# A change to a kernel

A Trainium2 kernel in Tile for eight cores. Each change is traced through the code before it is run; then its result is given, and at the end why.

## The inputs

From the reference program:

~~~python
D_MODEL = 1024
BATCH = 1
SEQ = 1024
DEPTH = 1
N_META = 16
D_MIX = D_MODEL
D_ATTN = D_MIX // 2
D_CONV = D_MIX - D_ATTN
ATTN_HEADS = 4
HEAD_DIM = D_ATTN // (2 * ATTN_HEADS)
V_HEAD_DIM = 2 * HEAD_DIM
ROPE_DIM = HEAD_DIM // 4
ROPE_THETA = 500000.0
CONV_WIDTH = 31
D_FF = 4 * D_MODEL
Q_BLOCK = 128
EPS = 1e-6
N_Q_COLS = ATTN_HEADS * 2 * HEAD_DIM
N_K_COLS = ATTN_HEADS * 2 * HEAD_DIM
N_V_COLS = ATTN_HEADS * V_HEAD_DIM
N_C_COLS = 2 * D_CONV
D_IN = N_Q_COLS + N_K_COLS + N_V_COLS + N_C_COLS
kernel_name = "hymba_diffattn_conformer_hybrid"
_drawn_inputs = setup_float32
def setup_float32(seed: int = 0) -> dict:
    key = jax.random.key(0)
    ks = jax.random.split(key, 20)
    f = jnp.float32
    n = lambda k, shape, s: (jax.random.normal(k, shape, f) * s).astype(f)
    return {
        "x": n(ks[0], (BATCH, SEQ, D_MODEL), 1.0),
        "meta_tokens": n(ks[1], (N_META, D_MODEL), 1.0),
        "norm1_gain": 1.0 + n(ks[2], (DEPTH, D_MODEL), 0.02),
        "w_in": n(ks[3], (DEPTH, D_MODEL, D_IN), D_MODEL ** -0.5),
        "q_norm_gain": 1.0 + n(ks[4], (DEPTH, HEAD_DIM), 0.02),
        "k_norm_gain": 1.0 + n(ks[5], (DEPTH, HEAD_DIM), 0.02),
        "lambda_q1": n(ks[6], (DEPTH, HEAD_DIM), 0.1),
        "lambda_k1": n(ks[7], (DEPTH, HEAD_DIM), 0.1),
        "lambda_q2": n(ks[8], (DEPTH, HEAD_DIM), 0.1),
        "lambda_k2": n(ks[9], (DEPTH, HEAD_DIM), 0.1),
        "subln_gain": 1.0 + n(ks[10], (DEPTH, V_HEAD_DIM), 0.02),
        "conv_w": n(ks[11], (DEPTH, CONV_WIDTH, D_CONV), CONV_WIDTH ** -0.5),
        "conv_b": n(ks[12], (DEPTH, D_CONV), 0.02),
        "conv_ln_gain": 1.0 + n(ks[13], (DEPTH, D_CONV), 0.02),
        "conv_ln_bias": n(ks[14], (DEPTH, D_CONV), 0.02),
        "w_out": n(ks[15], (DEPTH, D_MIX, D_MODEL), D_MIX ** -0.5),
        "norm2_gain": 1.0 + n(ks[16], (DEPTH, D_MODEL), 0.02),
        "w_up": n(ks[17], (DEPTH, D_MODEL, D_FF), D_MODEL ** -0.5),
        "w_down": n(ks[18], (DEPTH, D_FF, D_MODEL), D_FF ** -0.5),
    }
def setup_float32(seed=0):
    import zlib
    import numpy as np
    out = dict(_drawn_inputs(seed))
    spreads = {}
    factors = {'norm1_gain': 2.851,
     'q_norm_gain': 6.126,
     'k_norm_gain': 5.251,
     'lambda_q1': 4.294,
     'lambda_k2': 8.0,
     'subln_gain': 5.054,
     'conv_b': 4.123,
     'conv_ln_gain': 6.486,
     'conv_ln_bias': 7.658,
     'norm2_gain': 3.51}
    for name, (base, spread) in spreads.items():
        noise = np.random.default_rng([zlib.crc32(name.encode()), seed]).standard_normal(out[name].shape)
        drawn = base * np.exp(spread * noise) if base else spread * noise
        out[name] = __import__('jax').numpy.asarray(drawn.astype(out[name].dtype))
    for name, factor in factors.items():
        out[name] = (out[name] * factor).astype(out[name].dtype)
    return out
def setup_inputs():
    return {k: jnp.asarray(v).astype(jnp.bfloat16) for k, v in setup_float32(0).items()}
~~~

## The kernel

This version passes the check below.

~~~python
import contextlib
import numpy as np
from concourse import bass, mybir
from concourse.libnrt import PhysicalAddress, get_dma_mask_from_physical, logical_to_physical_core_id
from concourse.masks import make_identity
AF = mybir.ActivationFunctionType
ALU = mybir.AluOpType
AX = mybir.AxisListType
BF = mybir.dt.bfloat16
F32 = mybir.dt.float32
CORES = ("core_a", "core_b", "hbm")
GROUPS = [list(range(8))]
EPS = 1e-6
NM = 16
LAM_INIT = 0.2
PIECES = ((0, 320), (320, 320), (640, 256), (896, 128))
def input_shard_spec():
    return {
        "x": (None, CORES, None),
        "conv_w": (None, None, CORES),
        "conv_b": (None, CORES),
        "w_up": (None, None, "hbm"),
        "w_down": (None, "hbm", None),
    }
def tables():
    inv = (500000.0 ** (-np.arange(0, 16, 2, dtype=np.float32) / 16.0)).astype(np.float32)
    q = np.arange(128)
    tok = 4 * (q % 32) + q // 32
    pos = np.stack([NM + 128 * t + tok for t in range(8)] + [q], axis=1).astype(np.float32)
    ang = (pos[:, :, None] * inv[None, None, :]).astype(np.float32)
    c, s = np.cos(ang), np.sin(ang)
    rope = np.stack([np.concatenate([c, c], -1), np.concatenate([-s, s], -1)], axis=1).reshape(128, 288)
    mask = np.where(tok[None, :] <= tok[:, None], 0.0, -1e30)
    return rope.astype(np.float32), mask.astype(np.float32)
def kernel(tc, ins, outs):
    nc = tc.nc
    out = outs[0]
    with contextlib.ExitStack() as outer:
        keep = outer.enter_context(tc.sbuf_pool(name="keep", bufs=1))
        work = outer.enter_context(tc.sbuf_pool(name="work", bufs=3))
        wide = outer.enter_context(tc.sbuf_pool(name="wide", bufs=2))
        pb = outer.enter_context(tc.psum_pool(name="pb", bufs=4))
        ptp = outer.enter_context(tc.psum_pool(name="ptp", bufs=2))
        pms = outer.enter_context(tc.psum_pool(name="pms", bufs=1))
        def otile(shape, dt=F32):
            return pms.tile(shape, dt, name="po", tag="po")
        def qtile(shape, dt=F32):
            return pms.tile(shape, dt, name="pq", tag="pq")
        def big(shape, dt=F32):
            return pb.tile(shape, dt, name="big", tag="big")
        xa = [keep.tile([128, 8, 2, 128], BF, name=f"xa{j}") for j in range(4)]
        crecv = keep.tile([128, 8, 64], BF, name="crecv")
        orecv = keep.tile([128, 8, 128], BF, name="orecv")
        h2P = keep.tile([128, 8, 128], BF, name="h2P")
        precv = [keep.tile([128, n], BF, name=f"precv{i}") for i, (_, n) in enumerate(PIECES)]
        alls = [keep.tile([128, 8, n], BF, name=f"all{i}") for i, (_, n) in enumerate(PIECES)]
        shared = [t[:] for t in (*xa, crecv, orecv, h2P, *precv, *alls)]
        cc = outer.enter_context(tc.collective(replica_groups=GROUPS, shared_outs=shared, sems=len(shared)))
        sem = dict(zip(["x0", "x1", "x2", "x3", "c", "o", "h", "p0", "p1", "p2", "p3", "f0", "f1", "f2", "f3"], cc.sems))
        outer.enter_context(tc.manual_schedule())
        nc.scalar.preload_act_table_set("natural_log_exp_and_others")
        xp = keep.tile([128, 1024], BF, name="xp")
        nc.sync.dma_start(out=xp[:], in_=ins["x"][0].rearrange("(j p) d -> p j d", p=4))
        n1 = keep.tile([8, 128], BF, name="n1")
        nc.scalar.dma_start(out=n1[:], in_=ins["norm1_gain"].rearrange("o (c p) -> (o c) p", p=128))
        pid = nc.sync.partition_id()
        w = keep.tile([128, 8, 384], BF, name="w")
        wi = ins["w_in"][0].rearrange("(k p) f -> p k f", p=128)
        head = nc.sync.snap((pid // 2) * 128)
        own = nc.sync.snap(pid * 64)
        for lo, n, src in ((0, 64, own), (64, 64, own + 512), (128, 128, head + 1024), (256, 64, own + 1536), (320, 64, own + 2048)):
            nc.sync.dma_start(out=w[:, :, lo:lo + n], in_=wi[:, :, bass.ds(src, n)])
        rope_np, mask_np = tables()
        tab = keep.tile([128, 2, 9, 16], F32, name="tab")
        nc.sync.dma_start(out=tab[:].rearrange("p a t f -> p (a t f)"), in_=nc.inline_tensor(rope_np, name="rope_table")[:])
        xm = keep.tile([NM, 1024], BF, name="xm")
        nc.scalar.dma_start(out=xm[:], in_=ins["meta_tokens"][:, :])
        ident = keep.tile([128, 128], BF, name="ident")
        make_identity(nc, ident[:])
        cw = keep.tile([32, 64], BF, name="cw")
        nc.gpsimd.dma_start(out=cw[0:31, :], in_=ins["conv_w"][0])
        nc.gpsimd.dma_start(out=cw[31:32, :], in_=ins["conv_b"][:, :])
        anti = keep.tile([32, 32], BF, name="anti")
        nc.gpsimd.memset(anti[:], 0.0)
        nc.gpsimd.affine_select(out=anti[:, 0:31], in_=anti[:, 0:31], compare_op=ALU.not_equal, fill=1.0,
                                base=-30, pattern=[[1, 31]], channel_multiplier=1)
        nc.gpsimd.affine_select(out=anti[:, 31:32], in_=anti[:, 31:32], compare_op=ALU.not_equal, fill=1.0,
                                base=-31, pattern=[[1, 1]], channel_multiplier=1)
        grow = keep.tile([128, 2, 64], BF, name="grow")
        nc.gpsimd.dma_start(out=grow[:, 0, :], in_=ins["q_norm_gain"][:, :].to_broadcast([128, 64]))
        nc.gpsimd.dma_start(out=grow[:, 1, :], in_=ins["k_norm_gain"][:, :].to_broadcast([128, 64]))
        vec = keep.tile([32, 128], BF, name="vec")
        nc.gpsimd.memset(vec[:], 0.0)
        heat = keep.tile([128, 512], BF, name="heat")
        nc.vector.memset(heat[:], 0.0)
        eps = keep.tile([128, 1], F32, name="eps")
        nc.vector.memset(eps[:], EPS)
        hT = keep.tile([128, 2, 8 + 4 + 256], BF, name="hT")
        nc.vector.memset(hT[:, :, 0:8], 0.0)
        W2 = keep.tile([128, 2, 36], BF, name="W2")
        nc.vector.memset(W2[:], 0.0)
        V = keep.tile([128, 9, 128], BF, name="V")
        nc.vector.memset(V[:, 8, :], 0.0)
        identF = keep.tile([128, 128], F32, name="identF")
        nc.vector.tensor_copy(identF[:], ident[:])
        dc = keep.tile([128, 32], BF, name="dc")
        maskp = keep.tile([NM, 4], BF, name="maskp")
        gsel = keep.tile([NM, 4], BF, name="gsel")
        with nc.allow_low_precision("sums of one nonzero 0/1 entry"):
            nc.vector.tensor_reduce(dc[:], ident[:].rearrange("q (p c) -> q c p", p=4), axis=AX.X, op=ALU.add)
            nc.vector.tensor_reduce(maskp[:], ident[0:NM, 0:NM].rearrange("q (j p) -> q p j", p=4), axis=AX.X, op=ALU.add)
            nc.vector.tensor_reduce(gsel[:], ident[0:NM, 0:NM].rearrange("q (j p) -> q j p", p=4), axis=AX.X, op=ALU.add)
        Ps = [keep.tile([128, 1024 + 128], BF, name=f"P{i}") for i in range(3)]
        for P in Ps:
            nc.gpsimd.memset(P[:], 0.0)
        def warm(n, after=None):
            dummy = qtile([128, 512])
            for _ in range(n):
                nc.tensor.matmul(dummy[:], heat[:, 0:128] if after is None else after, heat[:], start=True, stop=True)
        wo = keep.tile([128, 8, 1024], BF, name="wo")
        wu = keep.tile([128, 8, 2048], BF, name="wu")
        wd = keep.tile([128, 16, 1024], BF, name="wd")
        wo_d = ins["w_out"][0].rearrange("(c p) d -> p c d", p=128)
        wu_d = ins["w_up"][0].rearrange("(c p) f -> p c f", p=128)
        wd_d = ins["w_down"][0].rearrange("(c p) d -> p c d", p=128)
        qk = keep.tile([128, 9, 2, 128], BF, name="qk")
        osend = keep.tile([128, 8, 128], BF, name="osend")
        csend = keep.tile([128, 8, 64], BF, name="csend")
        gT = keep.tile([128, 32], F32, name="gT")
        T = keep.tile([128, 2, 36, 32], BF, name="T")
        cb = keep.tile([128, 2], F32, name="cb")
        nlam = keep.tile([128, 1], F32, name="nlam")
        xT = keep.tile([128, 8, 128], BF, name="xT")
        xmT = keep.tile([128, 8, NM], BF, name="xmT")
        junk = qk[:, 0:4].rearrange("q t a b -> q (t a b)")
        ss = keep.tile([128, 4], F32, name="ss")
        nc.scalar.activation(junk[:, 0:512], xp[:, 0:512], AF.Square, accum_out=ss[:, 0:1])
        nc.vector.scalar_tensor_tensor(junk[:, 512:], xp[:, 512:], 1.0, xp[:, 512:], op0=ALU.mult, op1=ALU.mult, accum_out=ss[:, 1:2])
        nc.vector.tensor_add(ss[:, 2:3], ss[:, 0:1], ss[:, 1:2])
        nc.scalar.activation(ss[:, 3:4], ss[:, 2:3], AF.Ln, scale=1.0 / 1024, bias=eps[:])
        rx = keep.tile([128, 1], F32, name="rx")
        nc.scalar.activation(rx[:], ss[:, 3:4], AF.Exp, scale=-0.5)
        warm(6)
        pv = qtile([128, 8], BF)
        nc.tensor.transpose(pv[:], n1[:], ident[0:8, 0:8])
        nc.vector.tensor_copy(gT[:, 0:8], pv[:])
        aT = [keep.tile([128, 16, 128], BF, name=f"aT{i}") for i in range(2)]
        xn = aT[0][:].rearrange("p f q -> p (f q)").bitcast(F32)
        incs = []
        for j in range(4):
            lo = 256 * j
            if j % 2:
                nc.scalar.activation(xn[:, lo:lo + 256], xp[:, lo:lo + 256], AF.Copy, scale=rx[:])
            else:
                nc.vector.tensor_scalar_mul(xn[:, lo:lo + 256], xp[:, lo:lo + 256], rx[:])
        for j in range(4):
            lo = 256 * j
            pxt = ptp.tile([128, 2, 128], F32, name="pt", tag="pt")
            for c in range(2):
                nc.tensor.transpose(pxt[:, c, :], xn[:, lo + 128 * c:lo + 128 * (c + 1)], identF[:])
            nc.scalar.activation(xT[:, 2 * j + 1, :], pxt[:, 1, :], AF.Copy, scale=gT[:, 2 * j + 1:2 * j + 2])
            nc.vector.tensor_scalar_mul(xT[:, 2 * j, :], pxt[:, 0, :], gT[:, 2 * j:2 * j + 1])
            incs.append(cc.remote_dma_broadcast_einops(xa[j][:], xT[:, 2 * j:2 * j + 2, :], remote_sem=sem[f"x{j}"],
                                                       repeat="R p c f -> S p R c f"))
        for j in range(4):
            cc.wait_inc(sem[f"x{j}"], incs[j], acquire=[xa[j][:]])
        nc.gpsimd.tensor_copy(wo[:, 0:1, 0:1], xa[3][:, 0, 0, 0:1].unsqueeze(1))
        warm(2)
        ssm = keep.tile([NM, 3], F32, name="ssm")
        nc.scalar.activation(junk[:NM, :], xm[:], AF.Square, accum_out=ssm[:, 0:1])
        nc.scalar.activation(ssm[:, 1:2], ssm[:, 0:1], AF.Ln, scale=1.0 / 1024, bias=eps[:NM])
        nc.scalar.activation(ssm[:, 2:3], ssm[:, 1:2], AF.Exp, scale=-0.5)
        xmn = aT[1][0:NM].rearrange("p f q -> p (f q)").bitcast(F32)
        nc.scalar.activation(xmn, xm[:], AF.Copy, scale=ssm[:, 2:3])
        cwr = keep.tile([32, 2, 4, 32], BF, name="cwr")
        nc.vector.tensor_copy(cwr[:], cw[:].rearrange("k (g c) -> k g c", g=2).unsqueeze(2).to_broadcast([32, 2, 4, 32]))
        pu = ptp.tile([128, 2, 32], F32, name="pt", tag="pt")
        for g in range(2):
            nc.tensor.matmul(pu[:, g, :], cwr[:, g].rearrange("k p c -> k (p c)"), anti[:], start=True, stop=True)
        for p in range(4):
            nc.vector.tensor_copy(W2[32 * p:32 * p + 32, :, p:p + 31], pu[32 * p:32 * p + 32, :, 0:31])
        nc.vector.tensor_copy(cb[:], pu[:, :, 31])
        for g in range(2):
            nc.vector.tensor_tensor(T[:, g], W2[:, g, :].unsqueeze(2).to_broadcast([128, 36, 32]),
                                    dc[:].unsqueeze(1).to_broadcast([128, 36, 32]), op=ALU.mult)
        nc.vector.tensor_scalar_mul(grow[:, 0, :], grow[:, 0, :], 0.125)
        def proj(t):
            acc = big([128, 512])
            for c in range(8):
                nc.tensor.matmul(acc[:, 0:384], xa[c // 2][:, t, c % 2, :], w[:, c, :], start=c == 0, stop=c == 7)
            return acc
        NF = 3
        acc = {}
        acc[8] = otile([128, 384])
        for t in range(NF):
            acc[t] = big([128, 512])
        def first(cs):
            for c in cs:
                for t in range(NF):
                    nc.tensor.matmul(acc[t][:, 0:384], xa[c // 2][:, t, c % 2, :], w[:, c, :], start=c == 0, stop=c == 7)
        warm(3)
        first(range(0, 2))
        pmt = ptp.tile([128, 8, NM], F32, name="pt", tag="pt")
        for c in range(8):
            nc.tensor.transpose(pmt[:, c, :], xmn[:, 128 * c:128 * (c + 1)], identF[:NM, :NM])
        nc.vector.tensor_tensor(xmT[:], pmt[:], gT[:, 0:8].unsqueeze(2).to_broadcast([128, 8, NM]), op=ALU.mult)
        first(range(2, 4))
        for c in range(8):
            nc.tensor.matmul(acc[8][:NM, 0:384], xmT[:, c, :], w[:, c, :], start=c == 0, stop=c == 7)
        first(range(4, 8))
        acc[NF] = proj(NF)
        for c in range(0, 8, 2):
            nc.sync.dma_start(out=wo[:, c:c + 2, :], in_=wo_d[:, c:c + 2, :])
            if c == 0:
                maskf = keep.tile([128, 128], F32, name="maskf")
                nc.sync.dma_start(out=maskf[:], in_=nc.inline_tensor(mask_np, name="mask_table")[:])
        x = keep.tile([128, 1024], BF, name="x")
        nc.sync.dma_start(out=x[:], in_=ins["x"][0])
        lrow = keep.tile([128, 4, 64], BF, name="lrow")
        for i, nm in enumerate(("lambda_q1", "lambda_q2", "lambda_k1", "lambda_k2")):
            nc.sync.dma_start(out=lrow[:, i, :], in_=ins[nm][:, :].to_broadcast([128, 64]))
        nc.sync.dma_start(out=vec[8:16, :], in_=ins["norm2_gain"].rearrange("o (c p) -> (o c) p", p=128))
        nc.sync.dma_start(out=vec[16:20, :], in_=ins["conv_ln_gain"].rearrange("o (c p) -> (o c) p", p=128))
        nc.sync.dma_start(out=vec[20:24, :], in_=ins["conv_ln_bias"].rearrange("o (c p) -> (o c) p", p=128))
        nc.sync.dma_start(out=vec[24:25, :], in_=ins["subln_gain"][:, :])
        for c in range(8):
            nc.sync.dma_start(out=wu[:, c:c + 1, :], in_=wu_d[:, c:c + 1, :])
        for c in range(0, 8, 2):
            nc.sync.dma_start(out=wd[:, c:c + 2, :], in_=wd_d[:, c:c + 2, :])
        cmask = keep.tile([128, 128], BF, name="cmask")
        nc.gpsimd.tensor_copy(cmask[:], maskf[:])
        st8, state = {}, {}
        def a1(t):
            n = NM if t == 8 else 128
            ac = acc[t]
            sq = work.tile([128, 2, 64], F32, name="sq")
            s2 = work.tile([128, 2], F32, name="s2")
            e = work.tile([128, 64], F32, name="e")
            nc.scalar.activation(sq[:n].rearrange("q a d -> q (a d)"), ac[:n, 0:128], AF.Square)
            nc.scalar.activation(e[:n], ac[:n, 320:384], AF.Exp, scale=-1.0)
            nc.scalar.activation(V[:n, t, :], ac[:n, 128:256], AF.Copy)
            nc.vector.tensor_reduce(s2[:n], sq[:n], axis=AX.X, op=ALU.add)
            nc.vector.tensor_scalar(e[:n], e[:n], 1e18, 1.0, op0=ALU.min, op1=ALU.add)
            st8[t] = (n, s2, e)
        def a2(t):
            n, s2, e = st8[t]
            f = work.tile([128, 2], F32, name="f")
            lnf = work.tile([128, 2], F32, name="lnf")
            sg = work.tile([128, 64], F32, name="sg")
            nc.scalar.activation(lnf[:n], s2[:n], AF.Ln, scale=1.0 / 64, bias=eps[:n])
            nc.scalar.activation(sg[:n], e[:n], AF.Ln)
            nc.scalar.activation(f[:n], lnf[:n], AF.Exp, scale=-0.5)
            nc.scalar.activation(sg[:n], sg[:n], AF.Exp, scale=-1.0)
            st8[t] = (n, f, sg)
        def a3(t):
            n, f, sg = st8[t]
            ac = acc[t]
            y = work.tile([128, 2, 64], F32, name="y")
            for i in range(2):
                nc.vector.scalar_tensor_tensor(y[:n, i, :], ac[:n, 64 * i:64 * i + 64], f[:n, i:i + 1], grow[:n, i, :],
                                               op0=ALU.mult, op1=ALU.mult)
            h = work.tile([128, 64], BF, name="h")
            nc.vector.tensor_mul(h[:n], ac[:n, 256:320], sg[:n])
            if t < 8:
                nc.vector.transpose(hT[:, :, 12 + 32 * t:44 + 32 * t], h[:].rearrange("q (g c) -> q g c", g=2))
            t1 = work.tile([128, 2, 16], F32, name="t1")
            t2 = work.tile([128, 2, 16], F32, name="t2")
            nc.gpsimd.tensor_tensor(t1[:n], y[:n, :, 0:16], tab[:n, 0, t].unsqueeze(1).to_broadcast([n, 2, 16]), op=ALU.mult)
            nc.gpsimd.tensor_tensor(t2[:n, :, 0:8], y[:n, :, 8:16], tab[:n, 1, t, 0:8].unsqueeze(1).to_broadcast([n, 2, 8]), op=ALU.mult)
            nc.gpsimd.tensor_tensor(t2[:n, :, 8:16], y[:n, :, 0:8], tab[:n, 1, t, 8:16].unsqueeze(1).to_broadcast([n, 2, 8]), op=ALU.mult)
            nc.gpsimd.tensor_tensor(y[:n, :, 0:16], t1[:n], t2[:n], op=ALU.add)
            a = work.tile([128, 2, 2, 64], BF, name="a")
            nc.gpsimd.tensor_copy(a[:n, 0], y[:n, 0:1, :].to_broadcast([n, 2, 64]))
            nc.gpsimd.tensor_copy(a[:n, 1, 0, :], y[:n, 1, :])
            nc.gpsimd.tensor_tensor(a[:n, 1, 1, :], y[:n, 1, :], a[:n, 1, 0, :], op=ALU.subtract)
            st8[t] = (a, h)
        def meta_h():
            h = st8[8][1]
            hx = wide.tile([NM, 2, 4, 32], BF, name="hx")
            for g in range(2):
                nc.gpsimd.tensor_tensor(hx[:, g], h[:NM, 32 * g:32 * g + 32].unsqueeze(1).to_broadcast([NM, 4, 32]),
                                        maskp[:].unsqueeze(2).to_broadcast([NM, 4, 32]), op=ALU.mult)
            ph = otile([128, 2, 4])
            for g in range(2):
                nc.tensor.matmul(ph[:, g, :], hx[:, g].rearrange("q p c -> q (p c)"), gsel[:], start=True, stop=True)
            nc.vector.tensor_copy(hT[:, :, 8:12], ph[:])
        def b(t):
            n = NM if t == 8 else 128
            a = st8[t][0]
            pqk = qtile([128, 2, 128], BF)
            for i in range(1 if t == 8 else 0, 2):
                nc.tensor.transpose(pqk[:, i, :n], a[:n, i].rearrange("q b d -> q (b d)"), ident[:n, :n])
            if t == 8:
                nc.vector.tensor_copy(qk[:, 8, 1, :n], pqk[:, 1, :n])
            else:
                nc.vector.tensor_copy(qk[:, t], pqk[:])
        def scores(t):
            n = 128 * (t + 1)
            q = qk[:, t, 0, :]
            chunks = []
            for lo in range(0, n, 512):
                m = min(512, n - lo)
                s = big([128, 512])
                last = lo + m == n
                m0 = m - 128 if last else m
                if last:
                    nc.tensor.matmul(s[:, m0:m], ident[:], cmask[:], start=True, stop=False, skip_group_check=True)
                    nc.tensor.matmul(s[:, m0:m], q, qk[:, t, 1, :], start=False, stop=True, skip_group_check=True)
                if m0:
                    nc.tensor.matmul(s[:, :m0].rearrange("p (a b) -> p a b", b=128), q, qk[:, lo // 128:(lo + m0) // 128, 1, :],
                                     start=True, stop=True, skip_group_check=True)
                chunks.append([s, lo, m, m])
            if chunks[-1][2] == 512:
                s = big([128, 512])
                chunks.append([s, n, 0, 0])
            s, lo, m, _ = chunks[-1]
            nc.tensor.matmul(s[:, m:m + NM], q, qk[:, 8, 1, 0:NM], start=True, stop=True, skip_group_check=True)
            chunks[-1][3] = m + NM
            state[t] = chunks
        def maxes(t):
            chunks = state[t]
            nch = len(chunks)
            mx = work.tile([128, 4], F32, name="mx")
            for i, (s, lo, m, tot) in enumerate(chunks):
                nc.vector.tensor_reduce(mx[:, i:i + 1], s[:, :tot], axis=AX.X, op=ALU.max, negate=True)
            if nch > 1:
                nc.vector.tensor_reduce(mx[:, 3:4], mx[:, 0:nch], axis=AX.X, op=ALU.min)
                nm = mx[:, 3:4]
            else:
                nm = mx[:, 0:1]
            state[t] = (chunks, nm)
        def probs(t):
            chunks, nm = state[t]
            P = Ps[t % 3]
            l = work.tile([128, 4], F32, name="l")
            for i, (s, lo, m, tot) in enumerate(chunks):
                nc.scalar.activation(P[:, lo:lo + tot], s[:, :tot], AF.Exp, bias=nm, accum_out=l[:, i:i + 1])
            state[t] = (P, l, len(chunks))
        def trans(t):
            n = 128 * (t + 1)
            P, l, nch = state[t]
            pt = ptp.tile([128, 8, 128], BF, name="pt", tag="pt")
            for k in range(t + 1):
                nc.tensor.transpose(pt[:, k, :], P[:, 128 * k:128 * k + 128], ident[:])
            po_t = otile([128, 192])
            pmm = po_t[:, 128:192].bitcast(BF)
            nc.tensor.transpose(pmm, P[:, n:n + 128], ident[:])
            state[t] = (pt, po_t, l, nch)
        def evac(t):
            pt, po_t, l, nch = state[t]
            PT = wide.tile([128, 8, 128], BF, name="PT")
            PM = work.tile([128, 128], BF, name="PM")
            half = (t + 1) // 2
            if half:
                nc.scalar.activation(PT[:, 0:half, :], pt[:, 0:half, :], AF.Copy)
            nc.vector.tensor_copy(PM[:], po_t[:, 128:192].bitcast(BF))
            nc.vector.tensor_copy(PT[:, half:t + 1, :], pt[:, half:t + 1, :])
            rl = work.tile([128, 1], F32, name="rl")
            if nch > 1:
                nc.vector.tensor_reduce(l[:, 3:4], l[:, 0:nch], axis=AX.X, op=ALU.add)
                nc.vector.reciprocal(rl[:], l[:, 3:4])
            else:
                nc.vector.reciprocal(rl[:], l[:, 0:1])
            state[t] = (PT, PM, po_t[:, 0:128], rl)
        def pv(t):
            PT, PM, po, rl = state[t]
            for k in range(t + 1):
                nc.tensor.matmul(po, PT[:, k, :], V[:, k, :], start=k == 0, stop=False)
            nc.tensor.matmul(po, PM[:], V[:, 8, :], start=False, stop=True)
        def send(t):
            PT, PM, po, rl = state.pop(t)
            nc.scalar.activation(osend[:, t, :], po, AF.Copy, scale=rl[:])
        a1(8)
        a2(8)
        a3(8)
        for k in range(11):
            if k < 8:
                a1(k)
            if 0 <= k - 3:
                trans(k - 3)
            if 0 <= k - 2 < 8:
                scores(k - 2)
            if 0 <= k - 3:
                evac(k - 3)
            if 0 <= k - 2 < 8:
                maxes(k - 2)
            if k < 8:
                a2(k)
                a3(k)
            if k == 0:
                meta_h()
                b(8)
            if 0 <= k - 2 < 8:
                probs(k - 2)
            if 0 <= k - 3:
                pv(k - 3)
            if k == 8:
                py = big([128, 2, 256])
                for g in range(2):
                    for d in range(9):
                        nc.tensor.matmul(py[:, g, :], T[:, g, 4 * d:4 * d + 4, :].rearrange("q p c -> q (p c)"),
                                         hT[:, g, 12 - d:12 - d + 256], start=d == 0, stop=d == 8)
                Y = keep.tile([128, 8, 2, 32], BF, name="Y")
                for g in range(2):
                    nc.scalar.activation(Y[:, :, g, :], py[:, g, :].rearrange("q (t j) -> q t j", t=8), AF.Identity, bias=cb[:, g:g + 1])
                nc.vector.transpose(csend[:].rearrange("q t c -> q (t c)"), Y[:].rearrange("q t g j -> q (t g j)"))
                cinc = cc.remote_dma_broadcast_einops(crecv[:], csend[:], remote_sem=sem["c"], rearrange="R P S F -> S P R F")
                cc.wait_inc(sem["c"], cinc, acquire=[crecv[:]])
            more = {1: 4, 2: 5, 3: 6, 5: 7}
            if k in more:
                acc[more[k]] = proj(more[k])
            if 0 <= k - 1 < 8:
                b(k - 1)
            if 0 <= k - 3:
                send(k - 3)
        pv2 = qtile([128, 32], BF)
        nc.tensor.transpose(pv2[:], vec[:], ident[:32, :32])
        nc.vector.tensor_copy(gT[:, 8:32], pv2[:, 8:32])
        nc.vector.tensor_scalar_mul(gT[:, 24:25], gT[:, 24:25], 1.0 - LAM_INIT)
        lp = work.tile([128, 2, 64], F32, name="lp")
        nc.vector.tensor_mul(lp[:], lrow[:, 0:2, :], lrow[:, 2:4, :])
        ls = work.tile([128, 2], F32, name="ls")
        nc.vector.tensor_reduce(ls[:], lp[:], axis=AX.X, op=ALU.add)
        le = work.tile([128, 2], F32, name="le")
        nc.scalar.activation(le[:], ls[:], AF.Exp)
        nc.vector.tensor_sub(nlam[:], le[:, 1:2], le[:, 0:1])
        nc.vector.tensor_scalar_add(nlam[:], nlam[:], -LAM_INIT)
        mixT = keep.tile([128, 8, 128], BF, name="mixT")
        hb = keep.tile([128, 1024], BF, name="hb")
        h2T = keep.tile([128, 8, 128], BF, name="h2T")
        r2 = keep.tile([128, 1], F32, name="r2")
        cf = crecv[:].rearrange("p r c -> p (r c)")
        st = work.tile([128, 6], F32, name="st")
        mv = work.tile([128, 2], F32, name="mv")
        rc = work.tile([128, 1], F32, name="rc")
        z = keep.tile([128, 512], BF, name="z")
        nc.vector.bn_stats(st[:], cf)
        nc.vector.bn_aggr(mv[:], st[:])
        nc.scalar.activation(rc[:], mv[:, 1:2], AF.Ln, bias=eps[:])
        nc.scalar.activation(rc[:], rc[:], AF.Exp, scale=-0.5)
        nc.vector.tensor_scalar(z[:], cf, mv[:, 0:1], rc[:], op0=ALU.subtract, op1=ALU.mult)
        pz = qtile([128, 4, 128], BF)
        for c in range(4):
            nc.tensor.transpose(pz[:, c, :], z[:, 128 * c:128 * c + 128], ident[:])
        uz = keep.tile([128, 4, 128], F32, name="uz")
        ez = keep.tile([128, 4, 128], F32, name="ez")
        for c in range(4):
            nc.vector.tensor_scalar(uz[:, c, :], pz[:, c, :], gT[:, 16 + c:17 + c], gT[:, 20 + c:21 + c], op0=ALU.mult, op1=ALU.add)
        nc.scalar.activation(ez[:], uz[:], AF.Exp, scale=-1.0)
        nc.vector.tensor_scalar(ez[:], ez[:], 1e18, 1.0, op0=ALU.min, op1=ALU.add)
        nc.scalar.activation(ez[:], ez[:], AF.Ln)
        nc.scalar.activation(ez[:], ez[:], AF.Exp, scale=-1.0)
        nc.vector.tensor_mul(mixT[:, 4:8, :].rearrange("q c (j p) -> q c p j", p=4), uz[:].rearrange("q c (p j) -> q c p j", p=4),
                             ez[:].rearrange("q c (p j) -> q c p j", p=4))
        oinc = cc.remote_dma_broadcast_einops(orecv[:], osend[:], remote_sem=sem["o"], rearrange="R P S F -> S P R F")
        cc.wait_inc(sem["o"], oinc, acquire=[orecv[:]])
        nc.gpsimd.tensor_copy(wd[:, 8:9, 0:1], orecv[:, 0, 0:1].unsqueeze(1))
        for c in range(8, 16, 2):
            nc.sync.dma_start(out=wd[:, c:c + 2, :], in_=wd_d[:, c:c + 2, :])
        pho = [big([128, 512]) for _ in range(2)]
        for n in range(2):
            nc.tensor.matmul(pho[n][:], ident[:], x[:, 512 * n:512 * n + 512], start=True, stop=False)
        for c in range(4, 8):
            for n in range(2):
                nc.tensor.matmul(pho[n][:], mixT[:, c, :], wo[:, c, 512 * n:512 * n + 512], start=False, stop=False)
        ov = orecv[:].rearrange("p (h c) v -> p h c v", c=2)
        dd = keep.tile([128, 4, 128], F32, name="dd")
        dn = keep.tile([128, 4, 128], BF, name="dn")
        s4 = work.tile([128, 4], F32, name="s4")
        l4 = work.tile([128, 4], F32, name="l4")
        pd = ptp.tile([128, 4, 128], BF, name="pt", tag="pt")
        for hh in range(4):
            nc.vector.scalar_tensor_tensor(dd[:, hh, :], ov[:, hh, 1, :], nlam[:], ov[:, hh, 0, :], op0=ALU.mult, op1=ALU.add)
            nc.scalar.activation(junk[:, 128 * hh:128 * hh + 128], dd[:, hh, :], AF.Square, accum_out=s4[:, hh:hh + 1])
        for i in range(2):
            nc.scalar.activation(l4[:, 2 * i:2 * i + 2], s4[:, 2 * i:2 * i + 2], AF.Ln, scale=1.0 / 128, bias=eps[:])
            nc.scalar.activation(l4[:, 2 * i:2 * i + 2], l4[:, 2 * i:2 * i + 2], AF.Exp, scale=-0.5)
            for hh in range(2 * i, 2 * i + 2):
                nc.vector.tensor_scalar_mul(dn[:, hh, :], dd[:, hh, :], l4[:, hh:hh + 1])
                nc.tensor.transpose(pd[:, hh, :], dn[:, hh, :], ident[:])
        warm(2, dn[:, 3, :])
        for c in range(4):
            src = pd[:, c, :].rearrange("q (p j) -> q p j", p=4)
            dst = mixT[:, c, :].rearrange("q (j p) -> q p j", p=4)
            if c % 2:
                nc.scalar.activation(dst, src, AF.Copy, scale=gT[:, 24:25])
            else:
                nc.vector.tensor_scalar_mul(dst, src, gT[:, 24:25])
        for n in range(2):
            for c in range(4):
                nc.tensor.matmul(pho[n][:], mixT[:, c, :], wo[:, c, 512 * n:512 * n + 512], start=False, stop=c == 3)
        for n in range(2):
            lo = 512 * n
            nc.vector.tensor_copy(hb[:, lo:lo + 256], pho[n][:, 0:256])
            nc.scalar.activation(hb[:, lo + 256:lo + 512], pho[n][:, 256:512], AF.Copy)
        for n in range(4):
            pt8 = ptp.tile([128, 2, 128], BF, name="pt", tag="pt")
            for i in range(2):
                c = 2 * n + i
                nc.tensor.transpose(pt8[:, i, :], hb[:, 128 * c:128 * c + 128], ident[:])
            nc.vector.tensor_scalar_mul(h2T[:, 2 * n, :], pt8[:, 0, :], gT[:, 8 + 2 * n:9 + 2 * n])
            nc.scalar.activation(h2T[:, 2 * n + 1, :], pt8[:, 1, :], AF.Copy, scale=gT[:, 9 + 2 * n:10 + 2 * n])
        def pair_send(dst, src, s):
            for arm in tc.SwitchCoreId([mybir.EngineType.Pool]):
                peer = logical_to_physical_core_id(arm.logical ^ 1, arm.node_id_4)
                pa = PhysicalAddress.from_phys(peer)
                mask = get_dma_mask_from_physical(arm.pa.phys, peer)
                assert mask == 0xFFFF
                cc.remote_dma(dst, src, remote_sem=s, dma_engine_mask=mask, pid=pa.pnc, routing_id=pa.rid)
        pair_send(h2P[:], h2T[:], sem["h"])
        cc.wait_inc(sem["h"], 16, acquire=[h2P[:]])
        sh = work.tile([128, 2], F32, name="sh")
        nc.scalar.activation(junk, hb[:], AF.Square, accum_out=sh[:, 0:1])
        nc.vector.tensor_scalar(sh[:, 1:2], sh[:, 0:1], 1.0 / 1024, EPS, op0=ALU.mult, op1=ALU.add)
        nc.vector.reciprocal(r2[:], sh[:, 1:2])
        part, fin = xp, x
        for who, src in ((0, h2T), (1, h2P)):
            for q in range(4):
                u = big([128, 4, 128])
                for f in range(4):
                    for c in range(8):
                        nc.tensor.matmul(u[:, f, :], wu[:, c, (4 * q + f) * 128:(4 * q + f + 1) * 128], src[:, c, :], start=c == 0, stop=c == 7)
                ru = wide.tile([128, 4, 128], F32, name="ru")
                nc.scalar.activation(ru[:], u[:], AF.Relu)
                nc.vector.tensor_mul(aT[who][:, 4 * q:4 * q + 4, :], ru[:], ru[:])
        def down(who, i):
            lo, n = PIECES[i]
            p = big([128, 512])
            for f in range(16):
                nc.tensor.matmul(p[:, :n], aT[who][:, f, :], wd[:, f, lo:lo + n], start=f == 0, stop=f == 15)
            return p
        def partner(i):
            lo, n = PIECES[i]
            p = down(1, i)
            nc.scalar.activation(part[:, lo:lo + n], p[:, :n], AF.Copy)
            pair_send(precv[i][:], part[:, lo:lo + n], sem[f"p{i}"])
        def recv(i):
            cc.wait_inc(sem[f"p{i}"], 16, acquire=[precv[i][:]])
        finc = {}
        def mine(i):
            lo, n = PIECES[i]
            p = down(0, i)
            tsum = wide.tile([128, 320], F32, name="tsum")
            nc.vector.tensor_tensor(tsum[:, :n], p[:, :n], precv[i][:], op=ALU.add)
            nc.vector.scalar_tensor_tensor(fin[:, lo:lo + n], tsum[:, :n], r2[:], hb[:, lo:lo + n], op0=ALU.mult, op1=ALU.add)
            finc[i] = cc.remote_dma_broadcast_einops(alls[i][:], fin[:, lo:lo + n], remote_sem=sem[f"f{i}"], repeat="R p f -> S p R f")
        def store(i):
            lo, n = PIECES[i]
            cc.wait_inc(sem[f"f{i}"], finc[i], acquire=[alls[i][:]])
            nc.sync.dma_start(out=out[0].rearrange("(r p) d -> p r d", p=128)[:, :, lo:lo + n], in_=alls[i][:])
        partner(0)
        recv(0)
        partner(1)
        recv(1)
        mine(0)
        partner(2)
        store(0)
        recv(2)
        mine(1)
        partner(3)
        store(1)
        recv(3)
        mine(2)
        store(2)
        mine(3)
        store(3)
~~~

## The check

Each version is built for the chip and then run in the instruction-level simulator with its race detector on. The run must end, and the outputs must be finite and agree with the reference within bounds. A version can fail by a data race, a semaphore race, a deadlock, NaN or inf, wrong values, a read of memory that it has not written, or a refusal by the build. The simulator fills memory that was never written with NaN and refuses most reads of bytes that still belong to an earlier tile. Tile gives a tile its slot at its first write; tiles of one tag take their slots in the order in which the code first writes them, while other ready work may be reordered; a deadlock over slots is found when the kernel is built.

## Change 1, to the kernel above

~~~diff
--- before.py
+++ after.py
@@ -388,8 +388,9 @@
                 a2(k)
                 a3(k)
             if k == 0:
+                b(8)
+            if k == 7:
                 meta_h()
-                b(8)
             if 0 <= k - 2 < 8:
                 probs(k - 2)
             if 0 <= k - 3:
~~~

### Trace

1. The diff has two hunks. In the `if k == 0:` block `b(8)` stays and `meta_h()` goes. A new `if k == 7:` block calls `meta_h()`, after `a2(7)`, `a3(7)` and before `probs(5)` and `pv(4)`. It touches tile `h` of t=8 (pool `work`, tag "h", bufs=3), `hx` (pool `wide`), `ph` (pool `pms`, tag "po", bufs=1), and `hT[:, :, 8:12]`.

2. Does `b(8)` still have its input? It reads `st8[8][0]`, the tile `a` written in `a3(8)`, and writes `qk[:, 8, 1, :16]`. The first reader is `scores(0)` at k=2. `b(8)` uses the "pq" tag, not "po", so nothing it needs came from `meta_h`. Closed by `a = st8[t][0]`.

3. Is `hT[:, :, 8:12]` still written before its reader? The memset covers `hT[:, :, 0:8]` only, so columns 8 to 11 come from `nc.vector.tensor_copy(hT[:, :, 8:12], ph[:])`. The convolution reads `hT[:, g, 12 - d:12 - d + 256]` at k=8, d up to 8, so from column 4. In code order k=7 comes before k=8. As data flow this holds.

4. Does the name `st8[8]` survive? `a1(k)` to `a3(k)` write `st8[k]` with k from 0 to 7, so entry 8 is untouched and still holds `(a, h)`. The Python reference is good; the slot behind it is another matter.

5. Slots of tag "h", three of them. First writes are `nc.vector.tensor_mul(h[:n], ac[:n, 256:320], sg[:n])` in the order t=8, 0, 1, 2, 3, and so on. t=8 takes slot 0, t=0 slot 1, t=1 slot 2. t=2 at k=2 needs a fourth slot, so it must reuse that of t=8.
 The only reader of the t=8 tile is `nc.gpsimd.tensor_tensor(hx[:, g], h[:NM, ...])` in `meta_h`, as `a3` transposes h only `if t < 8`. Before the change that reader sat at k=0, ahead of t=2. Now it sits at k=7.

6. Can that reader run before the k=2 write? The kernel enters `tc.manual_schedule()`, whose name says that the written order is the issue order; its implementation is not printed. In written order, GpSimd reaches the `hx` operations only after `a3(3)` to `a3(7)`, whose first GpSimd line reads `y`. That `y` is written on VectorE by `scalar_tensor_tensor`, which for t=3 stands behind the `tensor_mul` into h of t=2.
 The Trainium skill's PSUM page says that the VectorE and GpSimd queues are strict FIFO. So: h(2) waits for the release of h(8); that release waits for `hx` at k=7; `hx` waits behind GpSimd work for t=3; that work waits for `y(3)`; `y(3)` waits behind h(2). The cycle is closed.

7. Would a hoist of the `hx` work dissolve this? Its inputs h(8) and `maskp` are ready from k=0 and `hx` has its own tag, so a free scheduler could move it forward. That leaves the second tile to examine, `ph`.

8. Slots of tag "po", one of them. The order was `acc[8]`, `ph`, `po_t(0)`, and so on. At k=7 it is now: `trans(4)` writes `po_t(4)`, then `meta_h` writes `ph`. `po_t(4)` is still needed by `pv(4)`, which accumulates into `po_t[:, 0:128]` later in k=7, and by `send(4)`, which reads it on ScalarE at the end of k=7.
 The `ph` matmul on TensorE must wait for the release of `po_t(4)`, and that release waits for `pv(4)`, a later TensorE matmul. The skill's TensorE page says that matmuls start and complete in program order, only weight loads being pulled ahead. This is a second cycle, on one engine. Before, `ph` followed only `acc[8]`, whose readers in `a1(8)` and `a3(8)` were already written.

9. Remaining places. The matmul shapes and operands in `meta_h` are unchanged and legal, and the `hx` tile has one allocation. The stale read of a reused h slot is not met first, since the slot is not handed over until its reader is done.

10. Two independent cycles arise: h(8) held across eight further h writes with three slots, and `ph` requested in the single "po" slot between `trans(4)` and `pv(4)`. Both follow from written order; only broad reordering in spite of `manual_schedule` would dissolve them. The h cycle is met first, at k=2. The forecast is a deadlock over slots, found when the kernel is built.

Verdict before the run: it deadlocks (chance of passing: 4 in 100).

### Result

The version deadlocked.

~~~text
concourse.bass_interp.DeadlockException: Deadlock detected!
Tile po_860 (needed by I-861, InstMatmult from kernel.py::285) is waiting for a slot of tag 'po' (without tag= or offset=, a tile's tag is its name) of pool 'pms' (bufs=1); all of that tag's slots are held by po_813.
If the tiles on a line above must be live at the same time, raise bufs= for their tag or give some of them another tag.
Core 0, ins I-862, InstMatmult from kernel.py::285 deadlocked waiting for instruction I-861, InstMatmult from kernel.py::285 to start in instruction I-862
Core 0, ins I-863, InstTensorCopy from kernel.py::286 deadlocked waiting for instruction I-862, InstMatmult from kernel.py::285 to complete in instruction I-863
Core 0, ins I-863, InstTensorCopy from kernel.py::286 deadlocked waiting for instruction I-861, InstMatmult from kernel.py::285 to complete in instruction I-863
Core 0, ins I-867, InstMatmult from kernel.py::368 deadlocked waiting for instruction I-862, InstMatmult from kernel.py::285 to start in instruction I-867
Core 0, ins I-868, InstMatmult from kernel.py::368 deadlocked waiting for instruction I-867, InstMatmult from kernel.py::368 to start in instruction I-868
Core 0, ins I-869, InstMatmult from kernel.py::368 deadlocked waiting for instruction I-868, InstMatmult from kernel.py::368 to start in instruction I-869
Core 0, ins I-872, InstMatmult from kernel.py::369 deadlocked waiting for instruction I-871, InstMatmult from kernel.py::368 to start in instruction I-872
Core 0, ins I-874, InstMatmult from kernel.py::292 deadlocked waiting for instruction I-872, InstMatmult from concourse/kernel
~~~

## Trying a fix

Step 8 found it: po_860 is `ph`; I-861 and I-862 are its matmuls, I-863 its copy. po_813, likely `po_t(4)`, holds the slot. I-867, at line 368, is in `pv(4)` behind I-862. The message is cut. `meta_h()` must follow `send(4)`; step 5's `h` also needs lasting storage.

~~~diff
--- before.py
+++ after.py
@@ -260,5 +260,5 @@
                 nc.vector.scalar_tensor_tensor(y[:n, i, :], ac[:n, 64 * i:64 * i + 64], f[:n, i:i + 1], grow[:n, i, :],
                                                op0=ALU.mult, op1=ALU.mult)
-            h = work.tile([128, 64], BF, name="h")
+            h = cw if t == 8 else work.tile([128, 64], BF, name="h")
             nc.vector.tensor_mul(h[:n], ac[:n, 256:320], sg[:n])
             if t < 8:
@@ -390,6 +390,4 @@
             if k == 0:
                 b(8)
-            if k == 7:
-                meta_h()
             if 0 <= k - 2 < 8:
                 probs(k - 2)
@@ -415,4 +413,6 @@
             if 0 <= k - 3:
                 send(k - 3)
+            if k == 7:
+                meta_h()
         pv2 = qtile([128, 32], BF)
         nc.tensor.transpose(pv2[:], vec[:], ident[:32, :32])
~~~

After `send(4)` the po slot is free; `ph` is copied to `hT` before `trans(5)` asks for it, and the convolution comes later still. `cw` has 32 rows of 64 bfloat16 values, its only reader is the earlier copy into `cwr`, and no space is added, so no rotating `h` slot stays held. The remaining risk is an overlooked dependency on `cw` or another long-held tile; both look small. Chance of passing: 91 in 100.

The patched version passed the check.

The run confirms that `meta_h()` after `send(4)` breaks the cycle; the patched version was not run on a chip. It cures the fault for the check and gives up only the earlier place within k=7. "must follow `send(4)`" is false: before `trans(4)` the slot is free too, by the code. "also needs lasting storage" is false: with h(8) held, two slots serve the other `h` tiles. The `cw` line, not tested alone, is not needed.

## Why change 1 failed

The rule comes from the message: a tile waits while all of its tag's slots are held. Here the code puts the matmuls that lead to the release behind the waiting one on TensorE. In the original kernel `meta_h()` stood at k=0, where only `acc[8]` had used "po", and its readers in `a1(8)` and `a3(8)` were already written.

On a chip. The build stops while the instructions are being ordered, so no program exists and nothing reaches a chip.

The trace in hindsight. The outcome was right, but the cause ranked first was wrong; step 8 holds the real one.

Step 5, "must reuse that of t=8", is false. Tile allocates from a free pool, and h(0) has its last reader, the `nc.vector.transpose`, in `a3(0)`; h(2) can take that slot while h(8) stays live. Step 6, "The cycle is closed", is therefore false. Step 10, "Two independent cycles" and "met first, at k=2", are false: there is one, at k=7. Step 1, "two hunks", is false: one is printed.

The message supports this: the only tile that it names as waiting is `ph`, and `trans(4)` at k=7 had already taken its slot. The patched version takes h(8) out of the `h` tag, so its pass does not test the `h` slots. Step 6 also rested on the unprinted `manual_schedule`; the message shows that the written TensorE order held here.

To carry over. When a call is moved, check for each tag with bufs=1 whether another tile of that tag is live at the new place, and whether its last use, or an instruction which that use waits for, stands behind the call's waiting instruction on an engine whose written order is kept, as under `manual_schedule` here. Here the last use, `send(4)`, is on ScalarE, but it waits for `pv(4)` on TensorE. With several slots, count the live tiles instead of assuming that slots are reused in rotation.
